# A change to a kernel

A Trainium2 kernel in raw Bass. Each change is traced through the code before it is run; then its result is given, and at the end why.

## The inputs

From the reference program:

~~~python
D_MODEL = 1024
BATCH = 1
SEQ = 512
DEPTH = 2
D_MIX = D_MODEL
W_CONV = D_MIX // 4
W_GLA = D_MIX // 4
W_MLA = D_MIX // 4
W_CFM = D_MIX // 4
SC_WIDTH = 3
GLA_HEADS = 4
GLA_DV = W_GLA // GLA_HEADS
GLA_DK = GLA_DV // 2
GLA_LOWRANK = 16
GLA_TAU = 16.0
GLA_CHUNK = 64
MLA_HEADS = 4
MLA_V_DIM = W_MLA // MLA_HEADS
MLA_NOPE = 64
MLA_ROPE = 32
MLA_Q_RANK = 256
MLA_KV_RANK = 128
ROPE_BASE = 10000.0
Q_BLOCK = 128
CFM_WIDTH = 31
D_FF = 2816
FFN_CONV_WIDTH = 3
DN_ALPHA = (2.0 * DEPTH) ** 0.25
DN_BETA = (8.0 * DEPTH) ** -0.25
EPS = 1e-5
SPLIT_SIZES = (
    W_CONV, W_CONV, W_CONV,
    GLA_HEADS * GLA_DK, GLA_HEADS * GLA_DK, W_GLA, W_GLA,
    GLA_LOWRANK, GLA_LOWRANK,
    MLA_Q_RANK, MLA_KV_RANK, MLA_ROPE,
    2 * W_CFM,
)
D_IN = sum(SPLIT_SIZES)
DEPTH_2 = 1
CTX_LEN = 256
GRID_W = 64
MIX_W = 2 * D_MODEL
SSD_HEADDIM = 64
SSD_W = 3 * MIX_W // 4
SSD_HEADS = SSD_W // SSD_HEADDIM
SSD_GROUPS = 4
SSD_HPG = SSD_HEADS // SSD_GROUPS
SSD_STATE = 128
def setup_inputs(seed=0):
    out = dict(first_inputs(seed))
    for name, value in second_inputs(seed + 1).items():
        if name != "x":
            out[name + "_2"] = value
    return out
def setup_inputs(seed=0):
    import zlib
    import numpy as np
    out = dict(_drawn_inputs(seed))
    spreads = {}
    factors = {'b_gla_a': 8.0,
     'g_gla_head': 6.704,
     'g_mla_q': 6.305,
     'g_mla_kv': 4.272,
     'g_cfm_ln': 5.17,
     'b_cfm_ln': 4.92,
     'g_branch': 3.417,
     'ctx_2': 7.158,
     'c_ctx_2': 8.0,
     'b_mod_2': 2.88,
     'norm1_w_2': 5.312,
     'norm2_w_2': 3.384,
     'conv_b_2': 21.996,
     'd_skip_2': 35.232,
     'ssd_norm_w_2': 6.205,
     'pool_scale_2': 2.799,
     'router_b_2': 6.975,
     'b1_2': 24.877,
     'b2_2': 64.0,
     'final_norm_w_2': 8.148}
    for name, (base, spread) in spreads.items():
        noise = np.random.default_rng([zlib.crc32(name.encode()), seed]).standard_normal(out[name].shape)
        drawn = base * np.exp(spread * noise) if base else spread * noise
        out[name] = jnp.asarray(drawn.astype(out[name].dtype))
    for name, factor in factors.items():
        out[name] = (out[name] * factor).astype(out[name].dtype)
    return out
~~~

## The kernel

This version passes the check below. Parts that the changes do not touch are left out, as marked.

~~~python
from contextlib import ExitStack
import numpy as np
import concourse.bass as bass
from concourse import mybir
P = 128
T = 512
TB = T // P
D = 1024
KD = D // P
DEPTH = 2
D_FF = 2816
KF = D_FF // P
# ... lines 13 to 15 left out
NOPE = 64
ROPE = 32
MIX = 256
# ... lines 19 to 23 left out
GRID_W = 64
GRID_ROWS = T // GRID_W
POOL_WINDOWS = (2, 4, 8, 16)
POOL_PAD = max(POOL_WINDOWS) // 2
# ... lines 28 to 32 left out
SSD_HEADS = GROUPS * HPG
HEAD_W = 64
SSD_W = SSD_HEADS * HEAD_W
GW = HPG * HEAD_W
XC = SSD_W // P
# ... lines 38 to 41 left out
SPLITS = 6
# ... lines 43 to 54 left out
RING = 8
TILE = 1024
TWO_PI = 2.0 * np.pi
WORK = 26016
# ... lines 59 to 74 left out
def offsets(spec, start=0):
    out, at = {}, start
# ... lines 77 to 93 left out
class Count:
    def __init__(self, key, found, prefix=()):
        self.key, self.found, self.prefix, self.n = key, found, prefix, 0
    def note(self, *name):
        self.found[self.prefix + name] = (self.key, self.n)
    def up(self, *names):
        self.n += 1
        for name in names:
            self.note(*name)
        return 1
# ... lines 104 to 107 left out
def build(nc, io, marks, found):
    with ExitStack() as ctx:
        def sb(name, shape, dt=F32):
# ... lines 111 to 113 left out
        pe_done, act_done, dve_done = sem("pe_done"), sem("act_done"), sem("dve_done")
# ... lines 115 to 118 left out
        s_bias = sem("expert_biases_loaded")
# ... lines 120 to 134 left out
        s_res = sem("residual_moved")
        s_used = sem("weight_tile_used")
        s_tile = [sem(f"weight_slot{r}_loaded") for r in range(RING)]
        bank_pairs = [ctx.enter_context(nc.psum_tensor(f"bank{i}", [P, 1024], F32)) for i in range(4)]
        banks = [bank_pairs[i // 2][:, i % 2 * 512:(i % 2 + 1) * 512] for i in range(8)]
# ... lines 140 to 144 left out
        ring = sb("ring", [P, RING, TILE])
        hT = sb("hT", [P, KD, T])
        x_at = -(-nc.sbuf_base // 32) * 32
        xT = sb("xT", [P, KD, T])
        sq = sb("sq", [P, KD, T])
        rows_sb = sb("rows", [P, NROWS])
        csil = sb("csil", [P, 16])
        modv = sb("modv", [P, 48, 2])
        gains = sb("gains", [P, 3, KD])
# ... lines 154 to 160 stand in the diff
        def const(name):
            a, n = CONST_AT[name]
            return consts[:, a:a + n]
        def col(l, name, i=0):
            a = COMMON_AT[name][0] if l is None else at_ + l * LAYER_N + LAYER_AT[name][0]
            return cols[:, a + i:a + i + 1]
        def col2(name, i=0, n=1):
            a = BLOCK2_AT[name][0] + i
            return cols[:, a:a + n]
# ... lines 170 to 173 left out
        def region(n):
            place[0] += n
            assert place[0] <= WORK, place
            return work[:, place[0] - n:place[0]]
# ... lines 178 to 217 left out
        split_parts += [nc.alloc_sbuf_tensor_at(f"split_part{2 + i}", [P, TILE], F32R,
                                                offset=x_at + 4 * (KD * T + i * TILE))[:] for i in range(4)]
# ... lines 220 to 225 left out
        y_start = place[0]
# ... lines 227 to 232 left out
        xw, xs = region(SSD_W), region(SSD_W)
# ... lines 234 to 242 left out
        b_t = sq[:, 0:GROUPS, :]
        c_t = sq[:, GROUPS:2 * GROUPS, :]
        hc = work[:, seg_at:seg_at + KD * CTX].rearrange("p (k t) -> p k t", t=CTX)
        conv_x = xw[:, 0:2 * T].rearrange("p (r t) -> p r t", t=T)
        conv_c = xs[:, 0:2 * CTX].rearrange("p (r t) -> p r t", t=CTX)
        pad_x = padc[:].rearrange("p a t -> p (a t)")[:, 0:2 * (T + 4)].rearrange("p (r t) -> p r t", t=T + 4)
# ... lines 249 to 255 stand in the diff
        pooled = work[:, xw_at + 2 * T:xw_at + 6 * T].rearrange("p (r t) -> p r t", t=T)
        pool_raw = [a[:].rearrange("p a t -> p (a t)")[:, i * T:(i + 1) * T] for a in (padc, pads) for i in range(2)]
        def squares(width):
            if width == T:
                return sq[:]
            return hT[:, 0:KD * width // T, :].rearrange("p k t -> p (k t)").rearrange("p (k t) -> p k t", t=width)
# ... lines 262 to 270 left out
        w_parts = [nc.alloc_sbuf_tensor_at(f"w_part{i}", [P, TILE], F32R, offset=x_at + 4 * i * TILE)[:] for i in range(8)]
        w_parts += [parts(f"w_part{8 + i}", 1, TILE)[:, 0, :] for i in range(2 * SPLITS - 8)]
        w_hi, w_lo = w_parts[0::2], w_parts[1::2]
        biases = parts("biases", 1, 3 * D)[:, 0, :]
# ... lines 275 to 282 left out
        biases_raw = work[:, raw_at:raw_at + 3 * D]
# ... lines 284 to 308 left out
        def when(*name):
            return marks[name][1] if marks is not None else 1
        def reached(*name):
            return (sems[marks[name][0]], marks[name][1]) if marks is not None else (pe_done, 1)
# ... lines 313 to 321 left out
        def bank_of(*name):
            return banks[marks[("bank",) + name][1] if marks is not None else 0]
        @block.sync
        def _(sp):
# ... lines 326 to 330 left out
            sp.dma_start(pos_i[64:128, :], io["positions"].to_broadcast([64, T])).then_inc(s_pos, 16)
            sp.dma_start(rows_sb[:], io["rows"].to_broadcast([P, NROWS])).then_inc(s_pos, 16)
            n_tiles = io["wstream"].shape[0]
            for n in range(n_tiles):
                if n >= RING:
                    sp.wait_ge(s_used, n + 1 - RING)
                sp.dma_start(ring[:, n % RING, :], io["wstream"][tile_at(n)]).then_inc(s_tile[n % RING], 16)
# ... lines 338 to 342 left out
            def load(e, t, signal, count):
# ... lines 344 to 349 left out
                sp.dma_start(ring[:, t % RING, :], src).then_inc(s_tile[t % RING], 16)
# ... lines 351 to 363 left out
            last = blocks_but_last(sp)
# ... lines 365 to 367 left out
            sp.wait_ge(s_put, last * 16 + 16)
# ... lines 369 to 371 left out
            sp.dma_start(io["out"].rearrange("p (k t) -> p k t", t=T), xT[:]).then_inc(s_out, 16)
            sp.wait_ge(s_out, 16)
        @block.gpsimd
        def _(pool):
# ... lines 376 to 379 left out
            did = Count("pool", found)
# ... lines 381 to 383 left out
            pool.wait_ge(pe_done, when("full", "up", DEPTH - 1, KF - 1, 1))
            pool.dma_start(hc, io["ctx"].rearrange("p (k t) -> p k t", t=CTX)).then_inc(s_ctx, 16)
            pool.wait_ge(act_done, when("norm_out", ("ln2", DEPTH - 1), KD - 1))
            pool.dma_start(residual.rearrange("p (k t) -> p k t", t=T), hT[:]).then_inc(s_res, 16)
# ... lines 388 to 394 stand in the diff
                    pool.dma_start(biases_raw[half * 32:half * 32 + 32, at:at + n], io[name]).then_inc(s_bias, 16)
            nc.gpsimd.iota(slot_row, pattern=[[P, TB]], base=T, channel_multiplier=1,
                           allow_small_or_imprecise_dtypes=True).then_inc(pool_done, did.up())
            nc.gpsimd.iota(token_row, pattern=[[P, TB]], base=-T, channel_multiplier=1,
# ... lines 399 to 404 left out
            pool.wait_ge(pe_done, when("full", "out2", KD - 1))
# ... lines 406 to 439 left out
            pool.wait_ge(dve_done, when("biases"))
# ... lines 441 to 471 left out
            last = blocks_but_last(pool)
# ... lines 473 to 476 left out
        def _(pe):
            did = Count("pe", found)
            state = {"job": 0, "tile": 0, "pending": 0, "stream": 0, "mod": 0}
            holder = [None] * 8
            def bank(*name):
                b = state["job"] % 8
                state["job"] += 1
                if holder[b] is not None:
                    pe.wait_ge(*reached("free", *holder[b]))
                holder[b] = name
                found[("bank",) + name] = ("bank", b)
                return banks[b]
            def mm(out, l, r, start, stop, *full):
                ins = nc.tensor.matmul(out, l, r, start=start, stop=stop)
                if full:
                    ins.then_inc(pe_done, did.up(("full",) + full))
                elif state["pending"]:
                    ins.then_inc(s_used, state["pending"])
                    state["pending"] = 0
            def loaded(index):
                n = state["tile"]
                state["tile"] += 1
                found[("tile", n)] = ("tile", index)
                pe.wait_ge(s_tile[n % RING], 16 * (n // RING + 1))
                return ring[:, n % RING, :]
            def tile():
                if state["stream"] == MOD_AT:
                    state["stream"] += 6 * KD
                state["stream"] += 1
                return loaded(state["stream"] - 1)
            def modulation(c):
                out = bank("mod_rows", c)
                pe.wait_ge(act_done, when("csil"))
                first = state["tile"] % RING
# ... lines 511 to 523 left out
            def modulation_turned(c):
                pe.wait_ge(act_done, when("mod_rows_kept", c))
                out = bank("mod", c)
                for i in range(4):
                    ins = nc.tensor.transpose(out[:, i * P:(i + 1) * P], mod_rows[:, c % 2, i * P:(i + 1) * P], ident)
                ins.then_inc(pe_done, did.up(("full", "mod", c)))
            def used(n=1):
                state["pending"] += n
# ... lines 532 to 557 left out
            def running(kind, tag, src, k, ready):
                if k == 0:
                    state[kind] = bank(kind, tag)
                pe.wait_ge(*reached(*ready, k))
                mm(state[kind][:], ones_d, src[:, k, :], k == 0, k == KD - 1, *((kind, tag) if k == KD - 1 else ()))
# ... lines 563 to 579 left out
            ident, ones, ones_mix, ones_d = const("ident"), const("ones"), const("ones_mix"), const("ones_d")
            norm(("in",), xT, 0, KD, ones_d)
            for l in range(DEPTH):
# ... lines 583 to 697 left out
                first = state["stream"]
# ... lines 699 to 709 left out
                def first_pair():
                    (hi0, lo0), (hi1, lo1) = split_tile(0), split_tile(1)
                    outs = [bank("up", l, 0, v) for v in range(2)]
# ... lines 713 to 729 left out
                def up(t, c, v):
                    hi, lo = split_tile(t)
                    pe.wait_ge(dve_done, when("w_lo", l, t))
                    out = bank("up", l, c, v)
                    for k in range(KD):
                        three(out, hi, lo, h_hi, h_lo, k, k, k == 0, k == KD - 1,
                              *(("up", l, c, v) if k == KD - 1 else ()))
                    did.note("split_used", l, t)
                    used()
                def down(t, p, m):
                    hi, lo = split_tile(t)
                    pe.wait_ge(dve_done, when("w_lo", l, t))
                    out = bank("down", l, p, m)
                    for c in range(8 * p, min(8 * p + 8, KF)):
                        if m == 0:
                            pe.wait_ge(dve_done, when("act_ff", l, c))
                        last = c in (8 * p + 7, KF - 1)
# ... lines 747 to 773 left out
            def turn(c):
                for kind, n, src in (("x", TB, conv_x[:, c % 2] if c < XC else b_t[:, c - XC]),
# ... lines 776 to 778 left out
                    for b in range(n):
                        ins = nc.tensor.transpose(out[:, b * P:(b + 1) * P], src[:, b * P:(b + 1) * P], ident)
                    ins.then_inc(pe_done, did.up(("full", "tok", kind, c)))
# ... lines 782 to 802 left out
            def pool_projection(g):
                w = loaded(after_conv + z_tiles + g).rearrange("p (k m) -> p k m", m=P)
                chunks(("pool", g), lambda k: w[:, k, :], lambda k: xT[:, k, :], KD)
                used()
            def gate_projection(cg, b):
                out = bank("z", cg, b)
                for k in range(KD):
                    if b == 0 and k % 2 == 0:
                        state["z", k // 2] = loaded(after_conv + 4 * cg + k // 2).rearrange("p (k n) -> p k n", n=512)
                    mm(out[:], xT[:, k, b * P:(b + 1) * P], state["z", k // 2][:, k % 2, :], k == 0, k == KD - 1,
                       *(("z", cg, b) if k == KD - 1 else ()))
                if b == TB - 1:
                    used(4)
            pool_projection(0)
            pe.wait_ge(dve_done, when("la"))
            out = bank("cs")
            for b in range(NB):
                for d, tri in enumerate((const("upto"), const("from"))):
                    a = b * DT_W + d * SSD_HEADS
                    mm(out[:, a:a + SSD_HEADS], tri, la[:, b, d * SSD_HEADS:(d + 1) * SSD_HEADS], True, True,
# ... lines 823 to 829 stand in the diff
            for s, (d, kind, b) in enumerate(SCAN):
                if kind == "c" and s in POOL_BEFORE:
                    pool_projection(POOL_BEFORE[s])
                if kind == "x":
                    c_of = lambda g: c_t[:, g, b * P:(b + 1) * P]
                    out = bank("cb", s)
                    for g in range(GROUPS):
                        mm(out[:, g * P:(g + 1) * P], b_t[:, g, b * P:(b + 1) * P], c_of(g), True, True,
# ... lines 838 to 840 left out
                    gate_projection(*divmod(s - 2 * CB, TB))
                    def segments(g):
                        pe.wait_ge(dve_done, when("seg_in", s, g))
                        for half in range(2):
                            mm(bank("seg", s, g, half)[:, 0:GW], const(("after", "before")[d]),
# ... lines 846 to 854 left out
                    for g in range(GROUPS):
                        if g == 0:
                            pe.wait_ge(dve_done, when("state", SCAN_PREV[s]))
                        mm(bank("yoff", s, g)[:, 0:GW], c_of(g), states[:, d, g * GW:(g + 1) * GW], True, True,
# ... lines 859 to 864 left out
                pe.wait_ge(dve_done, when("xw", s))
                for g in range(GROUPS):
                    src = (btok if kind == "x" else bctx)[:, b, g * P:(g + 1) * P]
                    mm(bank("st", s, g)[:, 0:GW], src, xw[:, g * GW:(g + 1) * GW], True, True, "st", s, g)
# ... lines 869 to 903 stand in the diff
            for b in range(TB):
                mm(out[:, b * EXPERTS:(b + 1) * EXPERTS], logits_t[:, b * P:(b + 1) * P], idents, True, True,
                   *(("logits",) if b == TB - 1 else ()))
            for b in range(TB):
                for half in range(2):
                    out = bank("h2t", b, half)
                    for k in range(4):
                        ins = nc.tensor.transpose(out[:, k * P:(k + 1) * P],
                                                  xT[:, half * 4 + k, b * P:(b + 1) * P], ident)
                    ins.then_inc(pe_done, did.up(("full", "h2t", b, half)))
            pe.wait_ge(dve_done, when("chosen"))
            out = bank("rank")
            for b in range(TB + 1):
                for c in range(min(b + 1, TB)):
                    mm(out[:, b * EXPERTS:(b + 1) * EXPERTS], const("before") if c == b else ones, chosen[:, c, :],
                       c == 0, c == min(b, TB - 1), *(("rank",) if (b, c) == (TB, TB - 1) else ()))
            assert state["stream"] == io["wstream"].shape[0] - PAD_TILES
            for b in range(8):
                if holder[b] is not None:
                    pe.wait_ge(*reached("free", *holder[b]))
                    holder[b] = None
            assert state["pending"] == 0
            def meta_of_slots():
                for b in range(TB):
                    ins = nc.tensor.matmul(banks[7][:, 0:4], pick[:, b, :], picks_e[:, b, :], start=b == 0,
                                           stop=b == TB - 1)
                return ins
            def x_turned(half):
                out = banks[(6, 0)[half]]
                for k in range(4):
                    ins = nc.tensor.transpose(out[:, k * P:(k + 1) * P],
                                              block_rows[:, (half * 4 + k) * P:(half * 4 + k + 1) * P], ident)
                return ins
            def first_x_of_slots(half):
                out = banks[(6, 0)[half]]
                for k in range(4):
                    c = half * 4 + k
                    for b in range(TB):
                        ins = nc.tensor.matmul(out[:, k * P:(k + 1) * P], h2[:, b, c * P:(c + 1) * P],
                                               pick_first[:, b, :].bitcast(F32), start=b == 0, stop=b == TB - 1)
                ins.then_inc(pe_done, did.up(("first_x_t", half)))
# ... lines 945 to 948 left out
            for i in range(2):
                ins = nc.tensor.matmul(banks[5][0:1, i * P:(i + 1) * P], tab[:, i:i + 1], ident, start=True, stop=True)
            ins.then_inc(pe_done, did.up(("table_turned",)))
            first_x_of_slots(1)
            pe.wait_ge(dve_done, when("picks_e"))
            for b in range(TB):
                ins = nc.tensor.matmul(banks[7][:, 0:4], pick_first[:, b, :], picks_e_first[:, b, :], start=b == 0,
                                       stop=b == TB - 1)
            ins.then_inc(pe_done, did.up(("first_meta",)))
            pe.wait_ge(dve_done, when("table"))
            pe.wait_ge(dve_done, when("first_xg_kept"))
            pe.wait_ge(dve_done, when("biases"))
            pe.wait_ge(pool_done, when("second_pick"))
            def expert_block(i, more):
                turn_did = Count("pe", found, ("moe" if more else "moe_last",))
                def bias(out, at):
                    for n in range(2):
                        ins = nc.tensor.matmul(out[n][:], sel, biases[:, at + n * 512:at + (n + 1) * 512], start=True,
                                               stop=False)
                    return ins
                def product(t, left_hi, left_lo, out, k):
                    pe.wait_ge(s_lo, i * MOE_TILES + (t + 1))
                    hi, lo = w_hi[t % SPLITS], w_lo[t % SPLITS]
                    for p, (l, r) in enumerate(((left_hi, hi), (left_hi, lo), (left_lo, hi))):
                        for n in range(2):
                            ins = nc.tensor.matmul(out[n][:], l[:, k, :], r[:, n * 512:(n + 1) * 512], start=False,
                                                   stop=(k, p) == (KD - 1, 2))
                    ins.then_inc(s_freed, 1)
                def act_turned(half):
                    pe.wait_ge(moe_dve_done, in_turn(i, "act", half, more=more))
                    for k in range(4):
                        ins = nc.tensor.transpose(banks[6 + half][:, k * P:(k + 1) * P],
# ... lines 981 to 1014 left out
            last = blocks_but_last(pe)
# ... lines 1016 to 1035 left out
        def _(act):
            did = Count("act", found)
            norms = []
            def deviation(tag, eps="eps", width=T, scale=1.0, out=None):
# ... lines 1040 to 1047 left out
                nc.scalar.activation(out, bank_of("var", tag)[:, 0:width], ACT.Sqrt, bias=const(eps),
                    scale=scale).then_inc(act_done, did.up(("free", "var", tag), ("deviation", tag)))
# ... lines 1050 to 1351 left out
            nc.scalar.activation(flat(cs), bank_of("cs")[:, 0:NB * DT_W], ACT.Copy).then_inc(act_done,
# ... lines 1353 to 1361 left out
            for s, (d, kind, b) in enumerate(SCAN):
                if s in POOL_BEFORE:
                    pool_out(POOL_BEFORE[s])
                if kind == "x":
                    i = s - 2 * CB
                    act.wait_ge(s_res, 16)
                    act.wait_ge(pe_done, when("full", "z", *divmod(i, TB)))
                    act.wait_ge(act_done, did.n)
                    nc.scalar.activation(hT[:, i, :], bank_of("z", *divmod(i, TB))[:], ACT.Copy).then_inc(act_done,
# ... lines 1371 to 1382 left out
            for i in range(Z_BESIDE):
                act.wait_ge(act_done, did.n)
                nc.scalar.activation(hT[:, i, :], hT[:, i, :], ACT.Silu).then_inc(act_done, did.up(("z_silu", i)))
            act.wait_ge(dve_done, when("pool_pads"))
            for g in range(4):
                if g >= 2:
                    act.wait_ge(dve_done, when("pooled", g - 2))
                act.wait_ge(act_done, did.n)
                nc.scalar.activation(pool_in[:, g % 2, :, POOL_PAD:POOL_PAD + GRID_W], pool_raw[g].rearrange("p (r t) -> p r t", t=GRID_W), ACT.Copy).then_inc(act_done, did.up(("pool_kept", g)))
            def row_squares(b):
                act.wait_ge(dve_done, when("gated", Z_BESIDE + b))
                act.wait_ge(act_done, did.n)
                nc.scalar.activation(sq[:, 0:3, :].rearrange("p k t -> p (k t)"), ytok[:, b, :], ACT.Square,
                    accum_out=sumsq[:, b:b + 1]).then_inc(act_done, did.up())
            for i in range(Z_BESIDE, SSD_W // 512 * TB):
                act.wait_ge(dve_done, when("gated", i - 2) if i >= Z_BESIDE + 2 else when("scan_done"))
                act.wait_ge(pe_done, when("full", "z", *divmod(i, TB)))
                act.wait_ge(act_done, did.n)
                nc.scalar.activation(zs[:, i % 2, :], bank_of("z", *divmod(i, TB))[:], ACT.Silu).then_inc(act_done,
                    did.up(("free", "z") + divmod(i, TB), ("z_silu", i)))
                if i > Z_BESIDE:
                    row_squares(i - 1 - Z_BESIDE)
            row_squares(TB - 1)
# ... lines 1406 to 1428 stand in the diff
                if b == TB // 2:
                    act.wait_ge(dve_done, when("logits_less_max"))
                    act.wait_ge(act_done, did.n)
                    nc.scalar.activation(gate, gate, ACT.Exp).then_inc(act_done, did.up(("gate_exp",)))
                for half in range(2):
                    act.wait_ge(pe_done, when("full", "h2t", b, half))
                    act.wait_ge(act_done, did.n)
                    nc.scalar.activation(h2[:, b, half * 512:(half + 1) * 512], bank_of("h2t", b, half),
                        ACT.Copy).then_inc(act_done, did.up(("h2_row", b, half), ("free", "h2t", b, half)))
            n_tiles = io["wstream"].shape[0]
            by_slot = lambda b: banks[b].rearrange("p (k s) -> p k s", s=P)
            def round_tile(i, t):
                act.wait_ge(s_tile[t % RING], i * (16 * MOE_TILES // RING) + 16 * (n_tiles // RING + t // RING + 1))
                if t >= SPLITS:
                    act.wait_ge(s_freed, i * MOE_TILES + (t + 1 - SPLITS))
                nc.scalar.activation(w_hi[t % SPLITS], ring[:, t % RING, :], ACT.Copy).then_inc(s_hi, 1)
            act.wait_ge(pe_done, when("full", "h2t", TB - 1, 1))
            act.wait_ge(dve_done, when("normed_all", ("x2",)))
            for t in range(SPLITS):
                act.wait_ge(s_tile[t % RING], 16 * (n_tiles // RING + t // RING + 1))
                nc.scalar.activation(w_hi[t % SPLITS], ring[:, t % RING, :], ACT.Copy).then_inc(s_hi, 1)
            for half in range(2):
                act.wait_ge(pe_done, when("first_x_t", half))
                nc.scalar.activation(xg_hi[:, 4 * half:4 * half + 4, :], by_slot((6, 0)[half]),
                    ACT.Copy).then_inc(act_done, did.up(("first_xg_hi", half)))
            act.wait_ge(pe_done, when("first_meta"))
            nc.scalar.activation(meta, banks[7][:, 0:4], ACT.Copy).then_inc(act_done, did.up(("first_meta_kept",)))
            act.wait_ge(dve_done, when("table"))
            act.wait_ge(pool_done, when("first_route"))
            def expert_block(i, more):
                turn_did = Count("act", found, ("moe" if more else "moe_last",))
                def sigmoid(half):
                    act.wait_ge(moe_dve_done, in_turn(i, "g_part", half, more=more))
                    nc.scalar.activation(sig, g_part, ACT.Sigmoid, scale=SWIGLU_ALPHA).then_inc(moe_act_done,
                        turn_did.up(("sig", half)))
                def round_act(half):
                    act.wait_ge(moe_pe_done, in_turn(i, "act_t", half, more=more))
                    nc.scalar.activation(act_hi[:, 4 * half:4 * half + 4, :], by_slot(6 + half),
                        ACT.Copy).then_inc(moe_act_done, turn_did.up(("act_hi", half)))
# ... lines 1468 to 1470 left out
                if more:
                    act.wait_ge(moe_pe_done, in_turn(i, "meta", more=more))
                    nc.scalar.activation(meta, banks[7][:, 0:4], ACT.Copy).then_inc(moe_act_done,
# ... lines 1474 to 1493 left out
                for n in range(2):
                    nc.scalar.activation(y_slot[:, n * 512:(n + 1) * 512], banks[4 + n], ACT.Copy,
                        scale=gate_cur).then_inc(moe_act_done, turn_did.up(("y_kept", n)))
                if more:
                    turn_did.close()
            last = blocks_but_last(act)
# ... lines 1500 to 1508 left out
        def _(dve):
# ... lines 1510 to 1628 left out
                    nc.vector.tensor_copy(qc[0:NOPE, h, :], src[0:NOPE, :]).then_inc(dve_done, did.up(("free", "qh",
                        l, h)))
# ... lines 1631 to 1945 left out
            nc.vector.tensor_tensor(wdec[:], wdec[:], dt[:], ALU.mult).then_inc(dve_done, did.up(("free", "total")))
# ... lines 1947 to 1950 left out
            for s, (d, kind, b) in enumerate(SCAN):
# ... lines 1952 to 2028 left out
                first = s < 2
# ... lines 2030 to 2033 left out
                for g in range(GROUPS):
# ... lines 2035 to 2037 left out
                    if first:
                        dve.wait_ge(dve_done, did.n)
                        nc.vector.tensor_copy(st, src).then_inc(dve_done, did.up(("free", "st", s, g), ("state", s)))
                    else:
                        dve.wait_ge(dve_done, did.n)
                        nc.vector.tensor_tensor(st, st, src, ALU.add).then_inc(dve_done, did.up(("free", "st", s, g),
                            ("state", s)))
# ... lines 2045 to 2054 left out
            def pool_window(g):
# ... lines 2056 to 2059 left out
                lo, hi = POOL_PAD - window // 2 + 1, POOL_PAD + GRID_W + window // 2 - 1
# ... lines 2061 to 2064 left out
                while 2 * half < window:
                    lo, hi = lo + half, hi - half
                    dve.wait_ge(dve_done, did.n)
                    nc.vector.tensor_tensor(pool_s[:, 1 - cur, :, lo:hi], pool_s[:, cur, :, lo - half:hi - half],
                        pool_s[:, cur, :, lo + half:hi + half], ALU.add).then_inc(dve_done, did.up())
# ... lines 2070 to 2076 left out
                nc.vector.tensor_tensor(pooled[:, g, :].rearrange("p (r t) -> p r t", t=GRID_W), pool_s[:,
                    1 - cur, :, inner], u[:, :, inner], ALU.subtract).then_inc(dve_done, did.up(("pooled", g)))
# ... lines 2079 to 2084 left out
            gated(Z_BESIDE + 2), gated(Z_BESIDE + 3)
            dve.wait_ge(act_done, when("tok_dev"))
            nc.vector.reciprocal(rs_tok[:], rs_tok[:]).then_inc(dve_done, did.up())
            for b in range(TB):
# ... lines 2089 to 2108 stand in the diff
            nc.vector.memset(logits[:, :, EXPERTS:], NO_LOGIT).then_inc(dve_done, did.up())
            nc.vector.memset(sought[:, :, TOP_K:], NO_LOGIT).then_inc(dve_done, did.up())
            nc.vector.memset(picks[:, :, :, 3:4].bitcast(F32), 0.0).then_inc(dve_done, did.up())
            dve.wait_ge(pe_done, when("full", "router"))
# ... lines 2113 to 2120 left out
            for b in range(TB):
# ... lines 2122 to 2126 left out
                nc.vector.tensor_scalar(gate[:, b, :], logits[:, b, 0:EXPERTS], top8[:, b, 0:1], None,
                    ALU.subtract).then_inc(dve_done, did.up(("logits_less_max",)))
# ... lines 2129 to 2220 left out
            for half in range(2):
                c = slice(4 * half, 4 * half + 4)
                dve.wait_ge(act_done, when("first_xg_hi", half))
                nc.vector.tensor_tensor(xg_lo[:, c, :], by_slot((6, 0)[half]), xg_hi[:, c, :].bitcast(F32),
                    ALU.subtract).then_inc(dve_done, did.up(("first_xg_kept",)))
            for t in range(SPLITS // 2, SPLITS):
                rest_of_first_tile(t)
            def expert_block(i, more):
# ... lines 2229 to 2243 left out
                def rest_of_act(half):
                    c = slice(4 * half, 4 * half + 4)
                    dve.wait_ge(moe_act_done, in_turn(i, "act_hi", half, more=more))
                    nc.vector.tensor_tensor(act_lo[:, c, :], by_slot(6 + half), act_hi[:, c, :].bitcast(F32),
                        ALU.subtract).then_inc(moe_dve_done, turn_did.up(("act_lo", half)))
# ... lines 2249 to 2261 left out
                if more:
                    for half in range(2):
                        c = slice(4 * half, 4 * half + 4)
                        dve.wait_ge(moe_act_done, in_turn(i, "xg_hi", half, more=more))
                        nc.vector.tensor_tensor(xg_lo[:, c, :], by_slot((6, 0)[half]), xg_hi[:, c, :].bitcast(F32),
                            ALU.subtract).then_inc(moe_dve_done, turn_did.up(("xg_kept", half)))
# ... lines 2268 to 2271 left out
            last = blocks_but_last(dve)
            with dve.Fori(0, last) as i:
                expert_block(i, True)
            expert_block(last, False)
            dve.wait_ge(moe_pool_done, in_turn(last, "gate_cur", more=False))
            nc.vector.tensor_scalar(last_rows, iota, row_next, None, ALU.is_equal).then_inc(dve_done,
                did.up(("last_rows",)))
            for m in range(KD):
                dve.wait_ge(pe_done, when("full", "sums", m))
                nc.vector.scalar_tensor_tensor(out=hT[:, m, :], in0=bank_of("sums", m), scalar=modv[:, 5 * KD + m, 0:1],
# ... lines 2282 to 2287 stand in the diff
for _p in range(FFN_PARTS):
    _cs = range(8 * _p + (_p > 0), min(8 * _p + 9, KF))
    FFN_SEQ += [("up", _c, _v) for _c in _cs for _v in range(2)]
# ... lines 2291 to 2295 left out
for _l in range(DEPTH):
    MOD_AT_SPOT["var", ("ln1", _l)] = _l * (len(MOD_BEHIND) + 1)
    MOD_TURNED_AT[_l, 3] = _l * (len(MOD_BEHIND) + 1)
    for _i, _t in enumerate(MOD_BEHIND):
        MOD_AT_SPOT[_l, _t] = _l * (len(MOD_BEHIND) + 1) + 1 + _i
        MOD_TURNED_AT[_l, _t + 3] = _l * (len(MOD_BEHIND) + 1) + 1 + _i
assert DEPTH * (len(MOD_BEHIND) + 1) == MOD_CHUNKS
# ... lines 2303 to 2308 left out
PAD_TILES = 5
# ... lines 2310 to 2330 left out
    full = -(-k // 8) * 8
# ... lines 2332 to 2336 left out
def layer_tiles(inp, l):
    w = inp["w_in"][l]
    zeros = lambda n: np.zeros((D, n), w.dtype)
    cut, at = {}, 0
# ... lines 2341 to 2354 left out
    up = np.zeros((P, 512), w.dtype)
# ... lines 2356 to 2387 left out
def layout(inputs):
# ... lines 2389 to 2403 left out
    return {"x": np.ascontiguousarray(inp["x"][0].T.reshape(KD, P, T).transpose(1, 0, 2).reshape(P, KD * T)),
            "positions": inp["positions"], "cols": np.concatenate(cols, 1), "consts": constants(),
            "wstream": np.concatenate(tiles, 0), "iota": np.tile(np.arange(T, dtype=np.float32), (P, 1)),
# ... lines 2407 to 2410 left out
def kernel(**inputs):
# ... lines 2412 to 2414 left out
    def program(marks):
        nc = _bacc.Bacc("TRN2", target_bir_lowering=False, num_devices=1)
        io = {n: nc.dram_tensor(f"in_{n}", a.shape, mybir.dt.from_np(a.dtype), kind="ExternalInput").ap()
              for n, a in arrays.items()}
        io["out"] = nc.dram_tensor("out_h", (P, KD * T), F32, kind="ExternalOutput").ap()
        found = {}
# ... lines 2421 to 2426 left out
~~~

## The check

Each version is built for the chip and then run in the instruction-level simulator with its race detector on. The run must end, and the outputs must be finite and agree with the reference within bounds. A version can fail by a data race, a semaphore race, a deadlock, NaN or inf, wrong values, a read of memory that it has not written, or a refusal by the build. The simulator fills memory that was never written with NaN and refuses most reads of bytes that still belong to an earlier tile.

## Change 1, to the kernel above

~~~diff
--- before.py
+++ after.py
@@ -154,7 +154,9 @@
         rstd = sb("rstd", [P, 2, T])
         turn_tables = sb("turn_tables", [P, 2, T])
         cos_t, sin_t = turn_tables[:, 0, :], turn_tables[:, 1, :]
+        padc_at = -(-nc.sbuf_base // 32) * 32
         padc = sb("padc", [P, 2, T + CFM_TAPS - 1])
+        pads_at = -(-nc.sbuf_base // 32) * 32
         pads = sb("pads", [P, 2, T + 2])
         work_at = -(-nc.sbuf_base // 32) * 32
         work = sb("work", [P, WORK])
@@ -249,7 +251,14 @@
         pad_c = pads[:].rearrange("p a t -> p (a t)")[:, 0:2 * (CTX + 4)].rearrange("p (r t) -> p r t", t=CTX + 4)
         zs = xw[:, 0:2 * T].rearrange("p (r t) -> p r t", t=T)
         sumsq = sb("sumsq", [P, TB])
-        mixed = work[:, 0:(XC + 4) * T].rearrange("p (c t) -> p c t", t=T)
+        def rounded(name, at):
+            return nc.alloc_sbuf_tensor_at(name, [P, T], F32R, offset=at)[:]
+        mixed_hi = [rounded(f"mixed_hi{k}", work_at + 4 * k * T) for k in range(MIXED)]
+        lo_at = [at + 4 * i * T for at, n in ((work_at + 4 * (y_start + TB * SSD_W), 4), (work_at + 4 * (WORK - 6 * T), 6),
+                                              (padc_at, 2), (pads_at, 2), (x_at + 4 * 6 * T, 2)) for i in range(n)]
+        mixed_lo = [rounded(f"mixed_lo{k}", at) for k, at in enumerate(lo_at)]
+        out2_hi, out2_lo = ([rounded(f"out2_{('hi', 'lo')[o]}{i}", x_at + 4 * (2 * i + o) * T) for i in range(3)]
+                            for o in range(2))
         dt_t = states[:, 0, 0:NB * P]
         pool_in = states[:, 0, 0:2 * GRID_ROWS * 80].rearrange("p (r g t) -> p r g t", r=2, g=GRID_ROWS)
         pool_s = states[:, 1, 0:2 * GRID_ROWS * 80].rearrange("p (r g t) -> p r g t", r=2, g=GRID_ROWS)
@@ -388,7 +397,7 @@
             pool.wait_ge(s_res, 16)
             pool.wait_ge(dve_done, when("gated", Z_BESIDE - 1))
             pool.dma_start(hT[:], residual.rearrange("p (k t) -> p k t", t=T)).then_inc(s_res, 16)
-            pool.wait_ge(pe_done, when("full", "yt", XC - 1))
+            pool.wait_ge(pe_done, when("full", "yt", MIXED_ORDER[-1]))
             pool.dma_start(iota, io["iota"]).then_inc(s_iota, 16)
             for half in range(2):
                 for at, name, n in ((0, "b1", 2 * D), (2 * D, "b2", D)):
@@ -823,7 +832,7 @@
                        *(("cs",) if (b, d) == (NB - 1, 1) else ()))
             mm(bank("total")[:, 0:NB * DT_W], ones, la.rearrange("p b n -> p (b n)"), True, True, "total")
             pool_projection(1)
-            for i in range(PAD_TILES):
+            for i in range(PAD_TILES - PADS_LATE):
                 loaded(io["wstream"].shape[0] - PAD_TILES + i)
                 used()
             pe.wait_ge(act_done, when("conv_out", "x", XC + 2 * GROUPS - 1))
@@ -869,35 +878,83 @@
             for i in range(Z_BESIDE, SSD_W // 512 * TB):
                 gate_projection(*divmod(i, TB))
             w = loaded(after_conv + z_tiles + 4)
+            def bank_in(b, *name):
+                if holder[b] is not None:
+                    pe.wait_ge(*reached("free", *holder[b]))
+                holder[b] = name
+                found[("bank",) + name] = ("bank", b)
+                return banks[b]
             for g in range(4):
                 pe.wait_ge(dve_done, when("pooled", g))
-                mm(bank("poolw", g)[:], w[:, g * P:(g + 1) * P], pooled[:, g, :], True, True, "poolw", g)
+                out = bank_in(4 + g, "poolw", g)
+                for t in range(0, T, MIX):
+                    mm(out[:, t:t + MIX], w[:, g * P:(g + 1) * P], pooled[:, g, t:t + MIX], True, True,
+                       *(("poolw", g) if t + MIX == T else ()))
             used()
             state["stream"] = after_conv + z_tiles + 5
             for b in range(TB):
                 pe.wait_ge(dve_done, when("ynormed", b))
-            for c in range(XC):
-                out = bank("yt", c)
+            def yt(i):
+                c = MIXED_ORDER[i]
+                out = bank_in(4 + i % 4, "yt", c)
                 for b in range(TB):
                     ins = nc.tensor.transpose(out[:, b * P:(b + 1) * P], ytok[:, b, c * P:(c + 1) * P], ident)
+                    if b == 0 and state["pending"]:
+                        ins.then_inc(s_used, state["pending"])
+                        state["pending"] = 0
                 ins.then_inc(pe_done, did.up(("full", "yt", c)))
-            for m in range(KD):
-                out = bank("out2", m)
-                for k in range(XC + 4):
-                    if k % 8 == 0:
-                        w = tile().rearrange("p (k m) -> p k m", m=P)
-                    if m == 0:
-                        pe.wait_ge(act_done, when("mixed", k))
-                    mm(out[:], w[:, k % 8, :], mixed[:, k, :], k == 0, k == XC + 3,
-                       *(("out2", m) if k == XC + 3 else ()))
-                    if k % 8 == 7:
-                        used()
-                if m > 0:
-                    running("var", ("x2",), sq, m - 1, ("square", ("x2",)))
-            running("var", ("x2",), sq, KD - 1, ("square", ("x2",)))
+            def out2_var(m):
+                pe.wait_ge(*reached("square", ("x2",), m))
+                mm(state["var"][:], ones_d, sq[:, m, :], m == 0, m == KD - 1, *((("var", ("x2",))) if m == KD - 1 else ()))
+            def out2_products(half, outs, j, i):
+                k, n = MIXED_ORDER[i], half * MIXED + i
+                pe.wait_ge(act_done, when("out2_hi", n))
+                pe.wait_ge(dve_done, when("out2_lo", n))
+                if half == 0 and j == 0:
+                    pe.wait_ge(dve_done, when("mixed", k))
+                hi, lo = (a[n % 3][:, j * P:(j + 1) * P] for a in (out2_hi, out2_lo))
+                last = i == MIXED - 1
+                mm(outs[j][:], hi, mixed_hi[k], i == 0, False)
+                mm(outs[j][:], lo, mixed_hi[k], False, False)
+                mm(outs[j][:], hi, mixed_lo[k], False, last,
+                   *(("out2", 4 * half + j) if last else ("out2_used", n) if j == 3 else ()))
+                if j == 3:
+                    did.note("out2_used", n)
+            base = state["stream"]
+            yt(TURN_AHEAD)
+            for half in range(2):
+                outs = [bank_in(4 * half + j, "out2", 4 * half + j) for j in range(4)]
+                for i, k in enumerate(MIXED_ORDER):
+                    if i % 8 == 0:
+                        assert state["tile"] % 4 == 0
+                        found[("out2_tiles", half, i // 8)] = ("tile", state["tile"])
+                        for j in range(4):
+                            loaded(base + 2 * (4 * half + j) + k // 8)
+                    if i < MIXED - 2:
+                        for j in range(4):
+                            out2_products(half, outs, j, i)
+                    if i == 7:
+                        used(4)
+                    if half == 0 and i + TURN_AHEAD + 1 < MIXED:
+                        yt(i + TURN_AHEAD + 1)
+                    if half == 1 and i == 4:
+                        state["var"] = bank_in(0, "var", ("x2",))
+                    if half == 1 and i in (4, 6, 8, 10):
+                        out2_var((i - 4) // 2)
+                for j in range(4):
+                    for i in (MIXED - 2, MIXED - 1):
+                        out2_products(half, outs, j, i)
+                used(4)
+            state["stream"] = base + 2 * KD
+            for m in range(4, KD):
+                out2_var(m)
+            state["job"] = 1
             w = tile().rearrange("p (k m) -> p k m", m=P)
             columns(("router",), w, lambda k: xT[:, k, :], EXPERTS, T, ("norm_out", ("x2",)))
             used()
+            for i in range(PAD_TILES - PADS_LATE, PAD_TILES):
+                loaded(io["wstream"].shape[0] - PAD_TILES + i)
+                used()
             pe.wait_ge(dve_done, when("logits_t"))
             pe.wait_ge(pool_done, when("idents"))
             out = bank("logits")
@@ -1406,23 +1463,46 @@
             act.wait_ge(act_done, did.n)
             nc.scalar.activation(rs_tok[:], sumsq[:], ACT.Sqrt, bias=const("eps2"),
                 scale=1.0 / SSD_W).then_inc(act_done, did.up(("tok_dev",)))
-            for g in range(4):
-                act.wait_ge(pe_done, when("full", "poolw", g))
-                act.wait_ge(act_done, did.n)
-                nc.scalar.activation(mixed[:, XC + g, :], bank_of("poolw", g)[:], ACT.Copy, scale=col2("pool_scale",
-                    g)).then_inc(act_done, did.up(("free", "poolw", g), ("mixed", XC + g)))
-            for c in range(XC):
-                act.wait_ge(pe_done, when("full", "yt", c))
-                act.wait_ge(act_done, did.n)
-                nc.scalar.activation(mixed[:, c, :], bank_of("yt", c)[:], ACT.Copy, scale=col2("ssd_norm_w",
-                    c)).then_inc(act_done, did.up(("free", "yt", c), ("mixed", c)))
-            act.wait_ge(s_bias, 64)
-            act.wait_ge(dve_done, when("biases_cleared"))
-            nc.scalar.activation(biases[0:64, :], biases_raw[0:64, :], ACT.Copy).then_inc(act_done, did.up(("biases_hi",)))
-            for k in range(KD):
+            def round_out2(n):
+                half, i = divmod(n, MIXED)
+                k, first = MIXED_ORDER[i], when("out2_tiles", half, i // 8)
+                for j in range(4):
+                    act.wait_ge(s_tile[(first + j) % RING], 16 * ((first + j) // RING + 1))
+                if n >= 3:
+                    act.wait_ge(pe_done, when("out2_used", n - 3))
+                r = first % RING
+                nc.scalar.activation(out2_hi[n % 3].rearrange("p (j m) -> p j m", m=P),
+                    ring[:, r:r + 4, k % 8 * P:(k % 8 + 1) * P], ACT.Copy).then_inc(act_done, did.up(("out2_hi", n)))
+            def round_mixed(i):
+                k = MIXED_ORDER[i]
+                name, scale = (("poolw", k - XC), col2("pool_scale", k - XC)) if k >= XC else (("yt", k),
+                    col2("ssd_norm_w", k))
+                act.wait_ge(pe_done, when("full", *name))
+                nc.scalar.activation(mixed_hi[k], bank_of(*name)[:], ACT.Copy, scale=scale).then_inc(act_done,
+                    did.up(("mixed_hi", k)))
+            def square_out(k):
                 act.wait_ge(dve_done, when("mixer_out", k))
                 nc.scalar.activation(sq[:, k, :], hT[:, k, :], ACT.Square).then_inc(act_done, did.up(("square",
                     ("x2",), k)))
+            for g in range(4):
+                act.wait_ge(pe_done, when("full", "z", *divmod(SSD_W // 512 * TB - 1, TB)))
+                round_mixed(g)
+                if g < 3:
+                    round_out2(g)
+            for n in range(2 * MIXED):
+                if n + TURN_AHEAD < MIXED:
+                    round_mixed(n + TURN_AHEAD)
+                if n + 3 < 2 * MIXED:
+                    round_out2(n + 3)
+                if n == MIXED - 2:
+                    act.wait_ge(s_bias, 64)
+                    act.wait_ge(dve_done, when("biases_cleared"))
+                    nc.scalar.activation(biases[0:64, :], biases_raw[0:64, :], ACT.Copy).then_inc(act_done,
+                        did.up(("biases_hi",)))
+                if n in (MIXED + 3, MIXED + 5, MIXED + 7, MIXED + 9):
+                    square_out((n - MIXED - 3) // 2)
+            for k in range(4, KD):
+                square_out(k)
             deviation(("x2",), "eps2")
             shifted(("x2",), xT, xT, KD, lambda k: modv[:, 3 * KD + k, 0:1])
             for b in range(TB):
@@ -2089,20 +2169,50 @@
                 dve.wait_ge(dve_done, did.n)
                 nc.vector.tensor_scalar(ytok[:, b, :], ytok[:, b, :], rs_tok[:, b:b + 1], None,
                     ALU.mult).then_inc(dve_done, did.up(("ynormed", b)))
-            dve.wait_ge(pe_done, when("full", "yt", XC - 1))
-            nc.vector.memset(biases.bitcast(F32), 0.0).then_inc(dve_done, did.up(("biases_cleared",)))
-            for m in range(KD):
-                if m == 0:
-                    dve.wait_ge(s_res, 32)
-                if m == 1:
+            def rest_of_out2(n):
+                half, i = divmod(n, MIXED)
+                k, first = MIXED_ORDER[i], when("out2_tiles", half, i // 8)
+                r = first % RING
+                dve.wait_ge(act_done, when("out2_hi", n))
+                nc.vector.tensor_tensor(out2_lo[n % 3].rearrange("p (j m) -> p j m", m=P),
+                    ring[:, r:r + 4, k % 8 * P:(k % 8 + 1) * P],
+                    out2_hi[n % 3].bitcast(F32).rearrange("p (j m) -> p j m", m=P), ALU.subtract).then_inc(dve_done,
+                    did.up(("out2_lo", n)))
+            def rest_of_mixed(i):
+                k = MIXED_ORDER[i]
+                name, scale = (("poolw", k - XC), col2("pool_scale", k - XC)) if k >= XC else (("yt", k),
+                    col2("ssd_norm_w", k))
+                dve.wait_ge(act_done, when("mixed_hi", k))
+                nc.vector.scalar_tensor_tensor(out=mixed_lo[k], in0=bank_of(*name)[:], scalar=scale,
+                    in1=mixed_hi[k].bitcast(F32), op0=ALU.mult, op1=ALU.subtract).then_inc(dve_done,
+                    did.up(("mixed", k), ("free",) + name))
+            def mixer_out(m):
+                dve.wait_ge(pe_done, when("full", "out2", m))
+                nc.vector.scalar_tensor_tensor(out=hT[:, m, :], in0=bank_of("out2", m)[:], scalar=modv[:, 2 * KD + m,
+                    0:1], in1=hT[:, m, :], op0=ALU.mult, op1=ALU.add).then_inc(dve_done, did.up(("free", "out2", m),
+                    ("mixer_out", m)))
+            dve.wait_ge(dve_done, did.n)
+            for g in range(4):
+                rest_of_mixed(g)
+                if g < 3:
+                    rest_of_out2(g)
+            dve.wait_ge(s_res, 32)
+            for n in range(2 * MIXED):
+                if n + TURN_AHEAD < MIXED:
+                    rest_of_mixed(n + TURN_AHEAD)
+                if MIXED <= n < MIXED + 4:
+                    mixer_out(n - MIXED)
+                if n + 3 < 2 * MIXED:
+                    rest_of_out2(n + 3)
+                if n == MIXED - TURN_AHEAD:
+                    dve.wait_ge(pe_done, when("full", "yt", MIXED_ORDER[-1]))
+                    nc.vector.memset(biases.bitcast(F32), 0.0).then_inc(dve_done, did.up(("biases_cleared",)))
+                if n == MIXED + 8:
                     dve.wait_ge(act_done, when("biases_hi"))
                     nc.vector.tensor_tensor(biases[32:64, :], biases_raw[32:64, :], biases[32:64, :].bitcast(F32),
                         ALU.subtract).then_inc(dve_done, did.up(("biases",)))
-                dve.wait_ge(pe_done, when("full", "out2", m))
-                dve.wait_ge(dve_done, did.n)
-                nc.vector.scalar_tensor_tensor(out=hT[:, m, :], in0=bank_of("out2", m)[:], scalar=modv[:, 2 * KD + m,
-                    0:1], in1=hT[:, m, :], op0=ALU.mult, op1=ALU.add).then_inc(dve_done, did.up(("free", "out2", m),
-                    ("mixer_out", m)))
+            for m in range(4, KD):
+                mixer_out(m)
             rms_scaled(("x2",), xT, hT, lambda k: gains[:, 2, k:k + 1])
             dve.wait_ge(pe_done, when("full", "out2", KD - 1))
             dve.wait_ge(dve_done, did.n)
@@ -2282,6 +2392,10 @@
                     in1=hT[:, m, :], op0=ALU.mult, op1=ALU.add).then_inc(dve_done, did.up(("summed", m),
                     ("free", "sums", m)))
             rms_scaled(("final",), xT, hT, lambda k: col2("final_w", k))
+MIXED = XC + 4
+MIXED_ORDER = list(range(XC, XC + 4)) + list(range(8, XC)) + list(range(8))
+TURN_AHEAD = 4
+PADS_LATE = 3
 MOD_AT = DEPTH * (len(PROJ) + 4 + KD + 2 * KF + -(-KF // 8) * KD)
 FFN_PARTS = -(-KF // 8)
 FFN_SEQ = []
~~~

### Trace

1. Hunks in order.
 - Allocation: `padc_at` and `pads_at` are added.
 - Views: `mixed` is replaced by F32R tiles `mixed_hi[16]` (work), `mixed_lo[16]` (work, padc, pads, xT rows 6 and 7), and `out2_hi/lo[3]` (xT rows 0 to 5).
 - Pool: the wait before the iota and bias DMAs becomes `MIXED_ORDER[-1]`.
 - PE: two pads early and three late; `bank_in`; poolw in banks 4 to 7, split at 256 columns; yt in banks 4 to 7; out2 in two halves; var in bank 0; `job = 1`.
 - ACT: `round_out2`, `round_mixed`, `square_out`, with the bias rounding moved.
 - DVE: `rest_of_out2`, `rest_of_mixed`, `mixer_out`, with the bias memset and subtract moved.
 - Constants: XC = 12, MIXED = 16, order 12..15, 8..11, 0..7.

2. Sizes. `lo_at` holds 4+6+2+2+2 = 16 addresses. padc has 2*542 = 1084 floats and pads 2*514 = 1028, and two tiles need 1024. xT rows 6 and 7 fit, and `out2_hi/lo` use 6 rows (2i+o = 0..5). `mixed_hi` covers work floats 0..8191, exactly the old `mixed`. No tile exceeds its host.

3. Is the tile alignment assert met? After out2 come the router tile and 3 late pads, 4 in all, and out2 takes 2*2*4 = 16. Expert slots `t % RING` restart after `n_tiles`, so the total is a multiple of 8 in the passing code, and the pad count is unchanged. The out2 start N = total - 20, which is 4 mod 8. Groups sit at slots 4..7, 0..3, 4..7, 0..3, so `ring[:, r:r + 4, ...]` never wraps. The index is `base + 2 * (4 * half + j) + k // 8`: the first eight k are 12..15, 8..11 (k//8 = 1), the last eight 0..7 (k//8 = 0). Each tile is consumed once, and the weights match the old layout.

4. Can the weight loader starve? Tile N+3 needs `s_used >= N-4`. The last gate's `used(4)` is released by the first non-full poolw matmul, giving N-1. Tile N+7 needs N, released by the first transpose of `yt(4)`. Group 3 needs up to N+4: `used(4)` at i = 7 leaves on `yt(12)`. Group 4 needs N+8, released by the first matmul of n = 16. The router tile needs N+9 and the pads up to N+12, released after i = 7 of half 1. The final `used(4)` leaves on `out2_var(4)`, a non-full mm. The last four leave on the logits mm with b = 0, before `assert state["pending"] == 0`.

5. May a slot be overwritten while ACT or DVE reads it? PE waits for `out2_hi` and `out2_lo` of n before its products, and `used(4)` follows i = 7 or i = 15. The increment hangs on a later PE instruction, and the Trainium skill's TensorE page states matmuls complete in program order. The slot is free by then.

6. Cycle search, half 0. PE at i = m needs lo m (DVE trip m-3) and mixed (DVE trip m-4, or the preloop). It then issues `yt(m+5)`, needing the free of entry m+1, also DVE trip m-3. DVE trip n needs ACT trip n, which needs `yt(n+4)` from PE i = n-1 and `out2_used` n from PE i = n. At n = 0: `yt(4)` needs poolw 0 freed by DVE's preloop. At n = 11: `yt(15)` came at PE i = 10. All dependencies point backward.

7. Cycle search at the seam. PE defers i = 14 and 15 to the closing j loop. ACT trip 14 does `round_out2(17)`, waiting `out2_used` 14, noted at j = 3; this needs lo 14 and 15 from DVE trips 11 and 12. DVE trip 12 emits lo 15 before waiting for the last yt (PE i = 10). ACT then waits `s_bias` 64 and `biases_cleared`, both dependent only on that yt and DVE trip 12. DVE trip 16 waits full out2 0, finished by the end of half 0; half 1's n = 16..18 need lo from trips 13..15. No loop arises.

8. Half 1 and var. Bank 0 is taken at i = 4 after free out2 0 (DVE trip 16). `out2_var(0)` at PE n = 20 needs ACT trip 19, whose `round_out2(22)` needs used 19. The last interleaved one, m = 3 at PE n = 26, needs ACT trip 25, which needs used 25. These close. Banks 4..7 wait for the free of `yt(12..15)`, noted by `rest_of_mixed`.

9. PSUM collisions? ACT reads a yt bank after its full mark, DVE reads after `mixed_hi`, and PE reuses the bank only after DVE's free. `mixer_out(0..3)` reads banks 0..3 while PE writes 4..7. The poolw split uses start=True twice in one bank. By the PSUM page of the Trainium skill this clears bits and not data, so columns 0..255 survive.

10. Does anything still read xT when it becomes scratch? ACT's first `round_mixed` waits for the last full z, behind every pool and gate projection on PE. `out2_hi` and, through `mixed_hi`, `mixed_lo[14]` and `[15]` follow it. xT is rewritten for x2 in `rms_scaled` after `mixer_out(7)`, which waits for the last out2 product.

11. Removed own-engine waits. `round_mixed` follows `tok_dev`, before which ACT waited on `did.n`; tok_dev touches only rs_tok, sumsq and eps2. DVE has `dve.wait_ge(dve_done, did.n)` before the new block. `out2_lo[n % 3]` reuse at n follows `out2_hi` n, which followed `out2_used` n-3, and PE had waited for lo n-3. `out2_hi` closes through the same chain. hT is protected by `s_res` 32, and square_out's sq writes follow tok_dev's wait and mixer_out.

12. Legality. hi/lo and mixed tiles are all F32R, as `w_hi` and `xg_hi` are; var stays F32 by F32. `rest_of_mixed` takes one PSUM tensor. `rest_of_out2` has three [128,4,128] patterns in SBUF, all starting at partition 0. With marks None, `first` is 1 and the ring slice is 1:5, in range.

13. Arithmetic. start is set only at i = 0 on hi*hi, stop on the last hi*lo. Omitting lo*lo is the expert scheme. The scale is applied to both `mixed_hi` and the rest. Squares 0..3 then 4..7 sum to the same var.

14. Bookkeeping. The var names unpack to `"var", ("x2",)`. `job = 1` gives the router bank 1, whose holder out2 1 is freed by `mixer_out(1)`. `state["stream"] = base + 2 * KD` plus the router meets the stream assert.

15. Do `mixed_lo[0..9]` meet live bytes? They lie after ytok (y_start + 6144) and in the last 3072 floats of work. pooled (in xw/xs) is consumed before any yt completes. The placement of `biases_raw`, `biases`, iota and the slot rows, all written while out2 still reads the lo tiles, is in lines left out, so this stays undecided. The old timing put bias writes behind yt, which fits storage inside ytok; the new lo areas start just beyond it.

16. Weighing. Every printed chain of tiles, banks and waits closes. The riskiest new access is `mixed_lo` in work beside the bias and iota writes, whose addresses are not printed. Of printed accesses, the riskiest is scratch in xT, closed by `act.wait_ge(pe_done, when("full", "z", ...))`. The forecast is a pass, with a data race or wrong values from a hidden overlap as the alternative.

Verdict before the run: it passes the check (chance of passing: 75 in 100).

### Result

The version passed the check.

## Why change 1 passed

A near version failed with a data race:

~~~text
RaceCondition: Single-core race (core 0)
WRITE(out2_hi0_91) without proper synchronization with prior op READ(out2_hi0_91) which is DVE instruction #1696, but this WRITE is only synchronized with DVE instructions through #1695.
Prior Instruction I-17813 : DVE TensorTensor wait:S[act_done]>=1001 out=[dt.float32r@out2_lo0_94_set:[[512, 128], [1, 512]]] in=[dt.float32@sb_ring_set+4608:[[8192, 128], [1024, 4], [1, 128]], dt.float32@out2_hi0_91_set:[[512, 128], [1, 512]]] op=AluOpType.subtract  update:S[dve_done]++1
[cut]
~~~

From that version to this one:

~~~diff
--- before.py
+++ after.py
@@ -917,5 +917,6 @@
                 mm(outs[j][:], hi, mixed_hi[k], i == 0, False)
                 mm(outs[j][:], lo, mixed_hi[k], False, False)
-                mm(outs[j][:], hi, mixed_lo[k], False, last, *(("out2", 4 * half + j) if last else ()))
+                mm(outs[j][:], hi, mixed_lo[k], False, last,
+                   *(("out2", 4 * half + j) if last else ("out2_used", n) if j == 3 else ()))
                 if j == 3:
                     did.note("out2_used", n)
@@ -924,6 +925,4 @@
             for half in range(2):
                 outs = [bank_in(4 * half + j, "out2", 4 * half + j) for j in range(4)]
-                if half == 1:
-                    state["var"] = bank_in(0, "var", ("x2",))
                 for i, k in enumerate(MIXED_ORDER):
                     if i % 8 == 0:
@@ -939,4 +938,6 @@
                     if half == 0 and i + TURN_AHEAD + 1 < MIXED:
                         yt(i + TURN_AHEAD + 1)
+                    if half == 1 and i == 4:
+                        state["var"] = bank_in(0, "var", ("x2",))
                     if half == 1 and i in (4, 6, 8, 10):
                         out2_var((i - 4) // 2)
@@ -2200,4 +2201,6 @@
                 if n + TURN_AHEAD < MIXED:
                     rest_of_mixed(n + TURN_AHEAD)
+                if MIXED <= n < MIXED + 4:
+                    mixer_out(n - MIXED)
                 if n + 3 < 2 * MIXED:
                     rest_of_out2(n + 3)
@@ -2205,6 +2208,4 @@
                     dve.wait_ge(pe_done, when("full", "yt", MIXED_ORDER[-1]))
                     nc.vector.memset(biases.bitcast(F32), 0.0).then_inc(dve_done, did.up(("biases_cleared",)))
-                if n in (MIXED + 1, MIXED + 2, MIXED + 3, MIXED + 4):
-                    mixer_out(n - MIXED - 1)
                 if n == MIXED + 8:
                     dve.wait_ge(act_done, when("biases_hi"))
~~~

The fragile spot is the reuse of the three `out2_hi`/`out2_lo` slots. ACT's `round_out2(n)` overwrites slot `n % 3` after only `act.wait_ge(pe_done, when("out2_used", n - 3))`. That wait must imply that DVE has finished `rest_of_out2(n - 3)`, which reads the slot.

It does so because the j == 3 product now increments `pe_done` itself: `("out2_used", n) if j == 3`. PE waited for `when("out2_lo", n)` before that product. At i = 15 the `("out2", ...)` increment serves instead.

In the near version `did.note("out2_used", n)` raised nothing and recorded the previous count. For n = 0 that was `yt(4)`, which waits only for bank 4's free from `rest_of_mixed(0)`, one DVE increment before `rest_of_out2(0)`. The message fits: the ring offset 4608 = 4·1024 + 512 is slot 4, k % 8 = 4, so k = 12, n = 0. The write is likely `round_out2(3)`, ordered through #1695 while the read is #1696.

With real increments, the near version's placement of the var bank and `mixer_out` would likely form a cycle (not run). PE at the start of half 1 would wait for `mixer_out(0)` in DVE trip 17, behind `rest_of_out2(19)`, which needs `out2_used` 16. The bank now comes at i == 4 and `mixer_out(0)` in trip 16. The deciding rule, that a wait orders only what precedes the counted increment, comes from the code and the message.

On a chip. No chip run of this version is shown, and a pass in the simulator leaves that open.

The trace in hindsight. The forecast was right. Step 11 decided it: "`out2_hi` n, which followed `out2_used` n-3, and PE had waited for lo n-3" is the chain the near version lacked. It took the mark as tied to the product; neither it nor step 7 ("noted at j = 3") quoted the increment that makes it so. Steps 7 and 8 correctly traced the var bank and `mixer_out` in their final places. Step 3's start slot of 4 rests on an inferred total, and the near message's ring offset agrees with it. Step 15 rested on left-out placements of `biases_raw`, `biases` and the iota rows; the pass shows no overlap that the simulator caught.

To carry over. When a small ring of scratch tiles is reused behind a named count, check that the name is recorded on an instruction that increments at or after the last use, since a bare `note` points at an earlier one where the last use does not itself increment. When that wait becomes real, retrace the bank waits for a cycle.
